# A change to a kernel

A Trainium2 kernel in raw Bass. Each change is traced through the code before it is run; then its result is given, and at the end why.

## The inputs

From the reference program:

~~~python
D_MODEL = 1024
BATCH = 1
SEQ = 512
DEPTH = 1
MEM_LEN = 256
RMS_EPS = 1e-6
RW_HEADS = 8
RW_HEAD_DIM = 64
RW_WIDTH = RW_HEADS * RW_HEAD_DIM
DECAY_LORA = 64
AAA_LORA = 64
LNX_EPS = 64e-5
L2_EPS = 1e-12
SW_HEADS = 8
SW_KV_HEADS = 2
SW_GROUP = SW_HEADS // SW_KV_HEADS
SW_HEAD_DIM = 64
SW_WIDTH = SW_HEADS * SW_HEAD_DIM
SW_KV_WIDTH = SW_KV_HEADS * SW_HEAD_DIM
WINDOW = 128
BLOCK = 128
ROPE_THETA = 10000.0
NEG_INF = -1e30
X_HEADS = 4
X_HEAD_DIM = 128
X_WIDTH = X_HEADS * X_HEAD_DIM
N_BRANCHES = 3
IN_SPLITS = (RW_WIDTH, RW_WIDTH, RW_WIDTH, DECAY_LORA, AAA_LORA, RW_WIDTH,
             SW_WIDTH, SW_KV_WIDTH, SW_KV_WIDTH, SW_WIDTH,
             X_WIDTH, X_WIDTH,
             N_BRANCHES * D_MODEL)
IN_WIDTH = sum(IN_SPLITS)
N_MEM = 256
A_HEADS = 8
HEAD_DIM = 64
A_WIDTH = A_HEADS * HEAD_DIM
IDX_HEADS = 4
IDX_DIM = 64
TOPK_MAX = 256
Q_BLOCK = 128
B_GROUPS = 8
B_WIDTH = D_MODEL - A_WIDTH
CONV_B_WIDTH = 31
MIX_WIDTH = A_WIDTH + B_WIDTH
D_FF = 2816
def setup_inputs(seed=0):
    out = dict(first_inputs(seed))
    for name, value in second_inputs(seed + 1).items():
        if name != "x":
            out[name + "_2"] = value
    return out
def setup_inputs(seed=0):
    import zlib
    import numpy as np
    out = dict(_drawn_inputs(seed))
    spreads = {}
    factors = {'mem_norm_g': 8.0,
     'w2': 3.443,
     'a0': 2.819,
     'k_k': 3.345,
     'lnx_g': 2.698,
     'lnx_b': 8.0,
     'q_norm_g': 8.0,
     'k_norm_g': 8.0,
     'sinks': 8.0,
     'xq_norm_g': 8.0,
     'xk_norm_g': 8.0,
     'norm_mix_g_2': 3.431,
     'conv_b_b_2': 3.574,
     'ln_b_g_2': 5.698,
     'ln_b_b_2': 7.142,
     'norm_cross_g_2': 8.0,
     'norm_mem_g_2': 8.0,
     'norm_ffn_g_2': 3.988,
     'ffn_conv_b_2': 6.032,
     'norm_final_g_2': 2.952}
    for name, (base, spread) in spreads.items():
        noise = np.random.default_rng([zlib.crc32(name.encode()), seed]).standard_normal(out[name].shape)
        drawn = base * np.exp(spread * noise) if base else spread * noise
        out[name] = __import__('jax').numpy.asarray(drawn.astype(out[name].dtype))
    for name, factor in factors.items():
        out[name] = (out[name] * factor).astype(out[name].dtype)
    return out
~~~

## The kernel

This version passes the check below. Parts that the changes do not touch are left out, as marked.

~~~python
import math
from contextlib import ExitStack
import numpy as np
import concourse.bass as bass
from concourse import mybir
P = 128
T = 512
NT = T // P
D = 1024
KD = D // P
M = 256
HD = 64
# ... lines 13 to 19 left out
PB = 8
MASKED = -1e30
# ... lines 22 to 26 left out
COLS = {}
# ... lines 28 to 34 left out
    COLS[_name] = (sum(n for _, n in COLS.values()), _n)
NCOLS = sum(n for _, n in COLS.values())
# ... lines 37 to 43 left out
def constants():
# ... lines 45 to 49 left out
    row, col = i[:, None], i[None, :]
# ... lines 51 to 85 left out
    after = np.where(col > row, MASKED, 0.0)
# ... lines 87 to 90 left out
class Signal:
    def __init__(self, sem):
        self.sem, self.n = sem, 0
    def inc(self, ins):
        ins.then_inc(self.sem, 1)
        self.n += 1
def build(nc, xt, memt, mem2t, weights, cols_d, cst_d, wa2_d, pos_d, pos2_d, out_d):
# ... lines 98 to 103 left out
    with ExitStack() as ctx:
# ... lines 105 to 112 left out
        cols = sb("cols", [P, NCOLS])
# ... lines 114 to 131 left out
        ya, yb, yc = take(4, T), take(4, T), take(4, T)
# ... lines 133 to 138 left out
        memq = mem.rearrange("p a b -> p (a b)").rearrange("p (a b) -> p a b", a=4)
# ... lines 140 to 142 left out
        skd, sv = take(2, T), take(NT, P)
        SP, PT = take(4, T), take(2, T)
# ... lines 145 to 173 left out
        mix = take(8, T)
        q2, qi, kd, kid = take(4, T), take(2, T), take(T), take(T)
        vwi = take(NT, 68)
# ... lines 177 to 211 left out
        def col(name, i=0, n=1, of=cols):
            o, m = COLS[name]
            assert i + n <= m
            return of[:, o + i:o + i + n]
        def con(name, i=0, n=P):
            o, m = CST[name]
            return cst[:, o + i * n:o + (i + 1) * n]
        def tok(t, n=P):
            return slice(t * n, (t + 1) * n)
# ... lines 221 to 226 left out
        v_done, v_read = signal("vbank_done"), signal("vbank_read")
        a_done, a_read = signal("abank_done"), signal("abank_read")
        o_done, o_read = signal("obank_done"), signal("obank_read")
# ... lines 230 to 238 left out
        bias_ready, exp_done, p_ready, pt_ready = (signal(n) for n in ("bias_ready", "exp_done", "p_ready", "pt_ready"))
# ... lines 240 to 253 left out
        operand_ready, sum_done, sum_read, qc_ready = (signal(n) for n in (
# ... lines 255 to 296 left out
        CROSSKV = [(who, n or KD) for who, n in stage_groups("cross kv", "conv norm")]
# ... lines 298 to 308 left out
        for first in (FRONT + 5 * KD, FRONT + 6 * KD, FRONT + 4 * KD, FRONT + 7 * KD, *range(GLU, GLU + 4 * KD, KD),
                      *range(FRONT, FRONT + 4 * KD, KD), *range(GLU + 4 * KD, GLU + 8 * KD, KD)):
# ... lines 311 to 321 left out
        CHUNKS = []
# ... lines 323 to 329 left out
        for first in (GLU - 64, OUT2 + 32, OUT2 + 32 + 64):
# ... lines 331 to 335 left out
        for p in range(NPANEL):
            ids = source[p * PB:(p + 1) * PB]
            parts = [0] + [b for b in range(1, PB) if ids[b] != ids[b - 1] + 1 or ids[b] % PB == 0] + [PB]
# ... lines 339 to 342 left out
        for g, (_, n) in enumerate(groups):
# ... lines 344 to 351 left out
        for m, (_, a, b, at) in enumerate(CHUNKS):
            if (at + 4 * (b - a)) % PB == 0:
                last_user[at // PB] = chunk_end(m)
        def group_panel(g):
            return sum(n for _, n in groups[:g]) // PB
# ... lines 357 to 364 left out
            return bank[4:8] if n % 2 == 0 else bank[0:4]
        def halves_of(a):
            return a[:, 0:HT], a[:, HT:T]
# ... lines 368 to 385 stand in the diff
            for hd in range(4):
                for j in range(2):
                    score = [[(xq[:, hd, tok(2 * j + u_)], km[:, hd, :])] for u_ in range(2)]
                    pv = [(lambda o: o[:, 0:2 * P],
                           [(vm[:, s, tok(hd)], lambda pt, s=s: pt[:, 2 * s * P:2 * (s + 1) * P]) for s in range(2)])]
                    dst = yc[:, hd, tok(j, 2 * P)]
                    jobs.append((M, P ** -0.5, score, None, None, pv, lambda o: o[:, 0:2 * P], dst, dst))
            return jobs
        def sparse_jobs():
            jobs = []
# ... lines 396 to 411 stand in the diff
            for hd in range(4):
                for j in range(2):
                    score = [[(qc[:, 2 * hd + c, tok(2 * j + u_)], k2[:, 2 * hd + c, :]) for c in range(2)] for u_ in range(2)]
                    pv = [(lambda o, c=c: o[:, 2 * c * P:2 * (c + 1) * P],
                           [(v2[:, s, tok(2 * hd + c)], lambda pt, s=s: pt[:, 2 * s * P:2 * (s + 1) * P]) for s in range(2)])
                          for c in range(2)]
                    jobs.append((M, (2 * P) ** -0.5, score, None, None, pv,
# ... lines 419 to 427 stand in the diff
        SPLIT = 14
        POOL_TAPS = TAPS - 1 + SPLIT - 1
        def even_fills(i):
            return 1, 1, 1
        def sparse_fills(i):
            return (1, 1, 1) if i % 2 == 0 else (1, 0, 1)
        def issued(fills, i):
            return sum(sum(fills(k)) for k in range(i + 1))
        block = ctx.enter_context(nc.Block())
        @block.tensor
        def _(pe):
            mm = nc.tensor.matmul
            bufs = {"att": (SP, PT), "sq": kk, "lo": sq}
            def slot(i):
                return bufs["lo"][:, i, :] if i < 4 else bufs["sq"][:, i - 4, :]
# ... lines 443 to 552 left out
            def other_rows(last):
                pe_rows.inc(last)
                pe.wait_ge(pe_rows.sem, pe_rows.n)
            rings = {"v": (2, v_done, v_read), "a": (4, a_done, a_read), "o": (6, o_done, o_read)}
            def take_bank(kind):
                b0, done, read = rings[kind]
                n = state[kind]
                state[kind] += 1
                if n >= 2:
                    pe.wait_ge(read.sem, n - 1)
                return bank[b0 + n % 2]
            def take_pair(kind):
                _, _, read = rings[kind]
# ... lines 566 to 570 left out
            def norm_sums(ones, norms, tiles, n=T, first=0):
                for i in range(norms):
                    o = take_bank("a")
                    for c in range(tiles):
                        state["sq"] += 1
                        pe.wait_ge(sq_ready.sem, state["sq"])
                        s = slot(first + i * tiles + c)
                        last = mm(o[:, 0:n], ones, s[:, 0:n], start=c == 0, stop=c == tiles - 1)
                    a_done.inc(last)
            def norm_total():
                state["total"] += 1
                pe.wait_ge(total_ready.sem, state["total"])
                single("a", con("ones"), slot(0))
            def single(kind, lhsT, rhs, n=T):
# ... lines 585 to 606 stand in the diff
                        att["p"] += 1
                        pe.wait_ge(p_ready.sem, att["p"])
                        o = take_bank("a")
                        pbuf = bufs["att"][0][:, (att["p"] - 1) % 4]
                        for s in range(nk // P):
                            for u_ in range(U):
                                last = nc.tensor.transpose(o[:, (U * s + u_) * P:(U * s + u_ + 1) * P],
# ... lines 614 to 632 stand in the diff
                for n in range(2):
                    for c in range(KD):
                        if g == 0 and n == 0:
                            next_h()
                        last = mm(o[:, n * M:(n + 1) * M], weight(), memg[:, c, :], start=c == 0, stop=c == KD - 1)
                        if g == 1 and n == 1 and c < KD - 1:
                            h_used.inc(last)
# ... lines 640 to 644 left out
            single("a", con("ones"), mem_squares[:, 0, :], M)
            memory_keys(1)
            for n in range(4):
                for _ in dense_tokens_pairs(memg, 2, normed=n == 0):
# ... lines 649 to 652 left out
            work = stream([hs] * 12)
# ... lines 654 to 656 left out
            norm_sums(con("ones"), 2, 1)
            fill(work, 2 + 4)
            norm_sums(con("ones"), 2, 1, first=2)
            fill(work, 3 * 4)
            fill(work, 2 * 4 + 3)
            pe.wait_ge(cst_in.sem, 16)
            norm_sums(con("head_ones"), 2, 1)
            fill(work, 1 + 4 + 3)
            norm_sums(con("head_ones"), 2, 1, first=2)
            finish(work)
            work = dense_tokens_pairs(h, NT)
            fill(work, 4)
            norm_sums(con("head_ones"), 1, 1, first=4)
            finish(work)
            dense(h)
            work = stream([hs] * 20)
            pe.wait_ge(norm_applied.sem, 2 + 4 + 4)
            def decay_sums(i):
                pe.wait_ge(lora_ready.sem, 1)
                single("a", wa2[0:64, tok(i)], lwa[0:64, :])
                single("a", wa2[64:128, tok(i)], lwa[64:128, :])
# ... lines 678 to 697 stand in the diff
            gates_from = state["o"]
            n_ml = n_xx = 0
            pe.wait_ge(head_done.sem, 4)
            for t in range(NT):
                for hb in range(2):
                    it = 2 * t + hb
                    heads = [(4 * hb + j, (4 * hb + j) // 2, 64 * (j % 2)) for j in range(4)]
                    def gram(o, slot_, lhs, rhs):
                        done = []
                        for j, (hd, i, p0) in enumerate(heads):
                            at = (2 * slot_ + j // 2) * P
                            done.append(mm(o[:, j % 2, at:at + P], lhs[p0:p0 + 64, i, tok(t)], rhs[p0:p0 + 64, i, tok(t)],
                                           start=True, stop=True))
                        return done[2:]
                    def chunk_gram(o, slot_, lhs, rhs):
                        done = []
                        for j, (hd, i, p0) in enumerate(heads):
                            at = (2 * slot_ + j // 2) * C
                            for c in range(2):
                                cols_ = tok(2 * t + c, C)
                                last = mm(o[64 * c:64 * c + 64, j % 2, at:at + C], lhs[p0:p0 + 64, i, cols_], rhs[p0:p0 + 64, i, cols_],
# ... lines 719 to 721 left out
                    def chunk_products(o, lhs, rhs, n=C):
                        for j in range(4):
                            for c in range(2):
                                rows = slice(64 * c, 64 * c + 64)
# ... lines 726 to 807 left out
                for c in range(2):
# ... lines 809 to 814 left out
                    for hd in range(8):
                        i, p0 = hd // 2, 64 * (hd % 2)
# ... lines 817 to 819 left out
                    if cc < 7:
                        o = take_bank("v")
                        for hd in range(8):
                            i, p0 = hd // 2, 64 * (hd % 2)
# ... lines 824 to 830 left out
            work = stream([hs] * 8)
# ... lines 832 to 847 left out
            pe.wait_ge(v_read.sem, state["v"])
# ... lines 849 to 853 left out
            work = stream([hs] * 12)
# ... lines 855 to 862 left out
            for t in range(SEL):
                nk = (2 + t) * P
                for hd in range(4):
                    p0 = 64 * (hd % 2)
# ... lines 867 to 870 left out
            for i in range(4):
                single("v", con("rot2"), q2[:, i, :])
                fill(work)
            finish(work)
            pe.wait_ge(rope_done.sem, 6 + 8)
            pe.wait_ge(norm_applied.sem, NA + 1)
            def conv_mean():
# ... lines 878 to 880 left out
                for i in range(4):
                    last = mm(o[:, :], con("ones"), mix[:, 4 + i, :], start=i == 0, stop=i == 3)
                end_group(last)
            def conv_variance():
                o = dense_bank()
                for i in range(4):
                    pe.wait_ge(squares_ready.sem, i + 1)
                    last = mm(o[:, :], con("ones"), slot(i), start=i == 0, stop=i == 3)
                end_group(last)
            def cross_kv():
                for n in range(8):
                    yield from dense_pairs([mem2[:, c, :] for c in range(KD)], M)
# ... lines 893 to 899 stand in the diff
            for j in range(6):
                for c in range(4):
                    last = mm(bank[2 + j][:, :], weight(), mix[:, c, :], start=c == 0, stop=False)
# ... lines 903 to 906 left out
            for j in range(6):
                for c in range(4):
                    last = mm(bank[2 + j][:, :], weight(), mix[:, 4 + c, :], start=False, stop=c == 3)
                end_group(last)
            for j in range(2):
                o = dense_bank()
                for c in range(KD):
                    last = mm(o[:, :], weight(), mix[:, c, :], start=c == 0, stop=c == KD - 1)
# ... lines 915 to 918 left out
            def square_sum():
                state["total"] += 1
                pe.wait_ge(total_ready.sem, state["total"])
                sum_done.inc(mm(bank[7][:, :], con("ones"), slot(0), start=True, stop=True))
# ... lines 923 to 929 stand in the diff
            def set_begin():
                g = state["group"]
                pe.wait_ge(dense_dve.sem, reads("dve", g - 2))
                if g == start["ffn pairs"] + 1:
                    pe.wait_ge(dense_act.sem, reads("act", g))
                a, b, c, d = set_banks(g - start["ffn pairs"])
                return (a[:, 0:HT], a[:, HT:T], d[:, 0:HT], d[:, HT:T], c[:, 0:HT], b[:, 0:HT], c[:, HT:T])
            pe.wait_ge(a_read.sem, state["a"])
            for n in range(2 * (HF - 1)):
                p1, p2, p3, p4, p5, p6, p7 = set_begin()
                w = [weight() for _ in range(2 * KD)]
                sums = wsum[:, n % 2]
                def product(o, lhs, rhs):
                    for c in range(4):
                        last = mm(o, lhs(c), rhs(c), start=c == 0, stop=c == 3)
                    return last
                def summed(i):
                    pe.wait_ge(wsum_ready.sem, 4 * (SETS + n) + i + 1)
                    return lambda c: sums[:, i, tok(c)]
                product(p1, lambda c: w[c], lambda c: h[:, c, 0:HT])
                part_done.inc(product(p2, lambda c: w[4 + c], lambda c: h[:, 4 + c, 0:HT]))
# ... lines 951 to 1001 left out
        def _(act):
            fn = nc.scalar.activation
            bufs = {"att": (SP, PT), "sq": kk, "lo": sq}
# ... lines 1005 to 1022 left out
            def norm_squares(srcs, n=T, scales=None, after=None, first=0, applied=None):
                act.wait_ge(norm_applied.sem, st["norm"] if applied is None else applied)
                for i, s in enumerate(srcs, first):
                    if after is not None:
                        act.wait_ge(dense_dve.sem, after + i + 1)
# ... lines 1028 to 1046 left out
            def silu_in(dst):
                o = dense_in()
                n = st["th"]
                if n >= 2:
                    act.wait_ge(silu_done.sem, n - 1)
                do(fn(dst, o[:, :], ACT.Copy, scale=0.5))
                do(fn(thz[:, n % 2], o[:, :], ACT.Tanh, scale=0.5), th_ready)
                dense_act_inc()
                st["th"] += 1
# ... lines 1056 to 1058 left out
            def copy_dense(dst, src, **kw):
                do(fn(dst, src, ACT.Copy, **kw), dense_act)
# ... lines 1061 to 1066 left out
            def gate():
                o = dense_in()
                n = st["gate"]
                st["gate"] += 1
                if n >= 2:
                    act.wait_ge(gate_used.sem, n - 1)
                do(fn(gt[n % 2], o[:, :], ACT.Tanh, scale=0.5), dense_act)
            def read_through(reading, stage_, pairs):
                while reading["done"] < through(stage_, pairs):
# ... lines 1076 to 1082 stand in the diff
                for i in range(n + 2):
                    read_through(reading, stage_, issued(fills, i - 2))
                    if i in before:
                        before[i]()
                    if i < n:
                        nk, scale, score, mask, sinks, *_ = jobs[i]
                        st["p"] += 1
                        act.wait_ge(bias_ready.sem, st["p"])
                        s = (st["p"] - 1) % 4
                        sbuf = bufs["att"][0][:, s]
                        raw_scores = sbuf
                        if mask is None:
                            act.wait_ge(v_done.sem, v_of[i] + 1)
                            raw_scores = bank[2 + v_of[i] % 2]
                        for u_ in range(len(score)):
                            if sinks is not None:
                                do(fn(small[:, s, 6 + u_:7 + u_], sinks[:, u_:u_ + 1], ACT.Exp, bias=small[:, s, 2 + u_:3 + u_], scale=1.0))
                            do(fn(sbuf[:, u_ * nk:(u_ + 1) * nk], raw_scores[:, u_ * nk:(u_ + 1) * nk], ACT.Exp,
                                  bias=small[:, s, 2 + u_:3 + u_], scale=scale, accum_out=small[:, s, 4 + u_:5 + u_]),
                               exp_done if u_ == len(score) - 1 else act_chain)
                    if i >= 2:
                        nk, _, score, *_ = jobs[i - 2]
# ... lines 1105 to 1111 stand in the diff
                        read_through(reading, stage_, issued(fills, i - 1) + fills(i)[0])
                read_through(reading, stage_, 4 * len(stage_))
            def a_read_inc():
                act.sem_inc(a_read.sem, 1)
                a_read.n += 1
            act.dma_start(cols[:, :], cols_d).then_inc(cols_in.sem, 16)
# ... lines 1118 to 1196 left out
            before = {KK_AT: kk_squares}
            for i in range(4):
                before[DECAY_AT[i] + 1] = lambda i=i: decay_tanh(i)
# ... lines 1200 to 1206 stand in the diff
            act.wait_ge(o_read.sem, 24)
            for t in range(NT):
                for hb in range(2):
                    it = 2 * t + hb
                    read_through(reading, GATED, GATE_PAIRS * it)
                    if hb == 0:
                        if t:
                            act.wait_ge(mn_ready.sem, 2 * t)
                        for dst in (bT, aT[:, :, 0:HD], kT, vT):
                            o = a_in()
                            src = o[:, :] if len(dst.shape) == 2 else o[:, :].rearrange("p (h d) -> p h d", h=8)
                            do(fn(dst, src, ACT.Copy), tm_ready)
# ... lines 1219 to 1245 left out
            def added_squares(first):
                act.wait_ge(norm_applied.sem, st["norm"])
                for i, tile in enumerate(PAIRED):
                    act.wait_ge(x_added.sem, first + i + 1)
# ... lines 1250 to 1302 left out
            for i in range(4):
                copy_dense(q2[:, i], dense_in()[:, :])
# ... lines 1305 to 1310 left out
            def conv_squares():
                for i in range(4):
                    act.wait_ge(conv_ready.sem, 3 + i + 1)
                    do(fn(slot(i), mix[:, 4 + i, :], ACT.Square), squares_ready)
# ... lines 1315 to 1318 left out
            def conv_tanh():
                for i in range(4):
                    act.wait_ge(conv_ready.sem, 3 + 4 + i + 1)
                    do(fn(tmp[:, i], mix[:, 4 + i, :], ACT.Tanh, bias=col("ln_b_b", i, of=half), scale=col("ln_b_g", i, of=half)), conv_th)
# ... lines 1323 to 1329 stand in the diff
            act.wait_ge(norm_applied.sem, st["norm"])
            nc.scalar.preload_act_table_set("natural_log_exp_and_others")
            norm_squares([x[:, i, :] for i in range(KD)], after=reads("dve", start["w_out_2"] - 1))
# ... lines 1333 to 1336 left out
            attention(cross_jobs())
# ... lines 1338 to 1344 left out
            def copy_p1(n):
                g = start["ffn pairs"] + n
# ... lines 1347 to 1370 left out
        def _(dve):
            V = nc.vector
            bufs = {"att": (SP, PT), "sq": kk, "lo": sq}
            def slot(i):
                return bufs["lo"][:, i, :] if i < 4 else bufs["sq"][:, i - 4, :]
            def mean_square(i):
                return bb[:, i, :] if i < 4 else kk[:, 1, :]
            st = {"dense": 0, "v": 0, "gate": 0, "o": 0, "rinv": 0, "square": 0, "used": 0, "tap": 0, "att": 0, "exp": 0}
            mine = [g for g, (w, _) in enumerate(groups) if w == "dve"]
            def do(ins, sig=dve_chain):
                sig.inc(ins)
                dve.wait_ge(sig.sem, sig.n)
            def signal_now(sig):
                dve.sem_inc(sig.sem, 1)
                sig.n += 1
# ... lines 1386 to 1389 left out
            def ts1(out, a, s1, o0, sig=dve_chain):
                do(V.tensor_scalar(out, a, s1, None, o0), sig)
            def stt(out, a, s, b, o0, o1, sig=dve_chain):
# ... lines 1393 to 1401 stand in the diff
                dve.wait_ge(dense_done.sem, g + 1)
                st["dense"] += 1
                return bank[g % 2]
            def gated(j, more):
                g = mine[st["dense"]]
                n = st["gate"]
                st["gate"] += 1
# ... lines 1409 to 1411 left out
                signal_now(gate_used)
                if more:
                    tt(partial[j], partial[j], tmp[:, 2], ADD)
            def read_through(reading, stage_, pairs):
                while reading["done"] < through(stage_, pairs):
                    f = reading["todo"].pop(0)
                    if f is not None:
# ... lines 1419 to 1422 left out
            def add_square(i, last=KD - 1, of=None):
                st["square"] += 1
                dve.wait_ge(square_ready.sem, st["square"])
                if i:
                    to, part = (slot(0), slot(i)) if of is None else (of[:, 0, :], of[:, i, :])
# ... lines 1428 to 1478 left out
            def rope_query(i):
                q = memq[:, i, :]
                for u_ in range(2):
                    rotated_sine(tmp[:, 1], q, HD * u_, HD * u_)
                tt(tmp[:, 0], q, trig[:, 1], MUL)
                tt(q, tmp[:, 0], tmp[:, 1], ADD, rope_done)
            def rope_key(s):
                own = slice(HD * s, HD * s + HD)
                for u_ in range(2):
                    rotated_sine(tmp[:, 1], skn, HD * u_, HD * s)
                    tt(tmp[HD * u_:HD * u_ + HD, 0], skn[own, :], trig[own, 1], MUL)
                tt(skd[:, s, :], tmp[:, 0], tmp[:, 1], ADD, rope_done)
            def rope(dst, src):
                tt(tmp[:, 0], src, trig[:, 1], MUL)
                o = v_in()
                tt(tmp[:, 1], o[:, :], trig[:, 0], MUL, v_read)
                tt(dst, tmp[:, 0], tmp[:, 1], ADD, rope_done)
            def rope_keys():
                tt(tmp[:, 0], kraw, trig[:, 1], MUL)
                o = v_in()
                tt(tmp[:, 1], o[:, :], trig[:, 0], MUL, v_read)
# ... lines 1500 to 1515 stand in the diff
                        o3 = o[:, 0:w].rearrange("p (u n) -> p u n", u=U)
                        if mask is None:
                            do(V.reduce_max(mx, o3, AX))
                        else:
                            for u_ in range(U):
                                part = slice(u_ * nk, (u_ + 1) * nk)
                                do(V.tensor_tensor_reduce(bufs["att"][0][:, s, part], o[:, part], mask, 1.0, TAKEN, ADD, MAX,
                                                          mx[:, u_:u_ + 1]), v_read if u_ == U - 1 else dve_chain)
                        if sinks is None:
                            ts1(nb_, mx, -scale, MUL, bias_ready)
                        else:
                            stt(mx, mx, scale, sinks, MUL, MAX)
                            ts1(nb_, mx, -1.0, MUL, bias_ready)
                    if 1 <= i <= n:
                        nk, scale, score, mask, sinks, *_ = jobs[i - 1]
                        U = len(score)
# ... lines 1532 to 1538 stand in the diff
                            tt(den, den, small[:, s, 6:6 + U], ADD)
                        do(V.reciprocal(small[:, s, 8:8 + U], den))
# ... lines 1541 to 1550 stand in the diff
                        else:
                            tt(dst, o, gate, MUL, o_read)
                    if i in after:
                        after[i]()
                read_through(reading, stage_, 4 * len(stage_))
            dve.wait_ge(cols_in.sem, 16)
            ts1(half[:, :], cols[:, :], 0.5, MUL, halves)
# ... lines 1558 to 1591 left out
            for i in range(5):
                ri = rinv_refined(i)
                dst = memq[:, i, :] if i < 4 else skn
# ... lines 1595 to 1597 left out
            def shifted(n):
                dve.wait_ge(raw_ready.sem, n + 1)
                cur, prev = raw[:, n % 2, 1:T + 1], raw[:, n % 2, 0:T]
                dst, m = MIXED[n]
# ... lines 1602 to 1609 left out
            def decay_sums(i):
                assert {4 + i, i} <= set(mixed)
                dve.wait_ge(decay_th.sem, 2 * i + 1)
                half_decay = -0.5 * EXP_HALF
                ts(E[0], E[0], half_decay, half_decay, MUL, ADD)
                dve.wait_ge(cst_in.sem, 16)
                do(V.tensor_tensor_scan(E[1], con("restart", 0, T), E[0], 0.0, MUL, ADD))
                sums = E[1].rearrange("p (c t) -> p c t", t=C)
                tt(gexp[:, i, 0:7], sums[:, 0:7, C - 1], sums[:, 0:7, C // 2 - 1], SUB)
                tt(gexp[:, i, 0:7], gexp[:, i, 0:7], sums[:, 1:8, C // 2 - 1], ADD)
                tt(E[2].rearrange("p (c t) -> p c t", t=C), sums, sums[:, :, C // 2 - 1:C // 2].broadcast_to([P, T // C, C]), SUB)
                dve.wait_ge(decay_th.sem, 2 * i + 2)
                tt(E[3], E[2], E[0], SUB, decay_ready)
                ts(E[5], E[5], 0.5, 0.5, MUL, ADD)
                ts(tmp[:, 0], E[5], -1.0, col("k_a", i), ADD, MUL)
                stt(k[:, i, :], tmp[:, 0], 1.0, k[:, i, :], ADD, MUL)
                stt(E[0], r[:, i, :], col("r_k", i), k[:, i, :], MUL, MUL, rk_ready)
                tt(bb[:, i, :], kk[:, i, :], E[5], MUL)
            def decay_apply(i):
# ... lines 1629 to 1634 left out
                o = v_in()
                tt(bonus[:, i, :], o[:, :], v[:, i, :], MUL, v_read)
                signal_now(head_done)
            def first_decay():
                kk_apply()
                decay_sums(0)
            after = {}
            for i in range(4):
                after[1 + i] = lambda i=i: rope_query(i)
                after[DECAY_AT[i] + 1] = lambda i=i: decay_sums(i)
                after[DECAY_AT[i] + 2] = lambda i=i: decay_apply(i)
            for s in range(2):
                after[5 + s] = lambda s=s: rope_key(s)
            after[KK_AT + 1] = first_decay
            after[10] = lambda: dve.wait_ge(silu_done.sem, 8)
# ... lines 1650 to 1656 stand in the diff
                return a.unsqueeze(1).unsqueeze(1).broadcast_to(b22)
            def f4(a):
                return a.rearrange("p (j b t) -> p b j t", j=2, b=2)
            def product(o, slot_):
                return o[:, :, 2 * slot_ * P:2 * (slot_ + 1) * P].rearrange("p b (j t) -> p b j t", j=2)
            def v_pair():
                st["v"] += 2
                dve.wait_ge(v_done.sem, st["v"])
                return vpair
            def o_pair():
                st["o"] += 2
                dve.wait_ge(o_done.sem, st["o"])
                return opair
            incl = mask4(con("inclT"))
            def chunk4(name, i=0):
                return con(name, i, C).unsqueeze(1).unsqueeze(1).broadcast_to([P, 2, 2, C])
# ... lines 1673 to 1790 left out
            def fast_take(name, n):
# ... lines 1792 to 1794 left out
                def both(o):
# ... lines 1796 to 1899 left out
            def conv_centre():
                o = dense_in()
                for i in range(4):
                    stt(mix[:, 4 + i, :], o[:, :], -1.0 / 512, mix[:, 4 + i, :], MUL, ADD, conv_ready)
                signal_now(dense_dve)
            def conv_scale():
                ri = rinv_in(0)
                for i in range(4):
                    tt(mix[:, 4 + i, :], mix[:, 4 + i, :], ri, MUL, conv_ready)
            def conv_gate():
                for i in range(4):
                    dve.wait_ge(conv_th.sem, i + 1)
                    ts(mix[:, 4 + i, :], mix[:, 4 + i, :], col("ln_b_g", i, of=half), col("ln_b_b", i, of=half), MUL, ADD)
# ... lines 1913 to 1919 stand in the diff
            conv_gate()
            for j in range(KD):
                add_tile(j, 1.0, 6)
# ... lines 1923 to 1931 left out
            for n in range(FAST):
                fast_take("cross q", n)
                for c in range(2):
                    tt(qc[:, n + 4 * c, :], tmp[:, c], ri, MUL, qc_ready)
                if n + 2 < FAST:
                    fast_weights("cross q", n + 2)
            signal_now(norm_applied)
            after = {i: (lambda i=i: fast_weights("cross o", i // 4, [i % 4])) for i in range(8)}
# ... lines 1940 to 1961 left out
            def pair_sums(n):
                if n >= 2:
                    dve.wait_ge(dense_done.sem, start["ffn pairs"] + n - 1)
# ... lines 1965 to 1967 left out
            def chunk_sums(m):
                j, k0, k1, at = CHUNKS[m]
# ... lines 1970 to 1973 left out
                elif m % 2 == 0:
                    dve.wait_ge(dense_done.sem, start["ffn pairs"] + 2 * (HF - 1) - 1 + m // 2)
# ... lines 1976 to 1979 left out
            def take_products(c11, c12_c21, c22):
# ... lines 1981 to 1984 left out
                def both(o):
# ... lines 1986 to 2035 left out
            dve.wait_ge(dense_act.sem, reads("act", start["ffn pairs"] - 1))
# ... lines 2037 to 2074 left out
        def _(pool):
# ... lines 2076 to 2079 left out
            dst = [y[:, n] for y in (yc, yb, ya) for n in range(4)]
# ... lines 2081 to 2114 left out
        def _(sp):
# ... lines 2116 to 2128 left out
def kernel(**inputs):
# ... lines 2130 to 2144 left out
    parts = [blocks(a["w_mem_kv"][0]), w_in[17:23], w_in[27:31], w_in[23:27], w_in[31:35]]
# ... lines 2146 to 2163 left out
    cols = np.zeros((P, NCOLS), np.float32)
# ... lines 2165 to 2204 left out
~~~

## The check

Each version is built for the chip and then run in the instruction-level simulator with its race detector on. The run must end, and the outputs must be finite and agree with the reference within bounds. A version can fail by a data race, a semaphore race, a deadlock, NaN or inf, wrong values, a read of memory that it has not written, or a refusal by the build. The simulator fills memory that was never written with NaN and refuses most reads of bytes that still belong to an earlier tile.

## Change 1, to the kernel above

~~~diff
--- before.py
+++ after.py
@@ -368,18 +368,20 @@
         def window_jobs():
             jobs = []
             for b in range(NT):
-                for pair in range(4):
-                    kv = pair // 2
-                    k0 = max(b - 1, 0) * P
-                    nk = (b + 1) * P - k0
-                    score = [[(memq[64 * u_:64 * u_ + 64, pair, tok(b)], skd[64 * u_:64 * u_ + 64, kv, k0:k0 + nk])]
-                             for u_ in range(2)]
-                    pv = [(lambda o, u_=u_: o[64 * u_:64 * u_ + 64, 0:P],
-                           [(sv[:, k0 // P + s, kv * HD:kv * HD + HD], lambda pt, s=s, u_=u_: pt[:, (2 * s + u_) * P:(2 * s + u_ + 1) * P])
-                            for s in range(nk // P)]) for u_ in range(2)]
-                    mask = con("causal", 1) if b == 0 else con("band", 0, 2 * P)
-                    jobs.append((nk, HD ** -0.5, score, mask, col("sinks", 2 * pair, 2), pv,
-                                 lambda o: o[:, 0:P], yb[:, pair, tok(b)], yb[:, pair, tok(b)]))
+                k0 = max(b - 1, 0) * P
+                nk = (b + 1) * P - k0
+                for kv in range(2):
+                    for u_ in range(2):
+                        rows, pairs = slice(64 * u_, 64 * u_ + 64), slice(2 * kv, 2 * kv + 2)
+                        score = [[(memq[rows, 2 * kv + i, tok(b)], skd[rows, kv, k0:k0 + nk])] for i in range(2)]
+                        pv = [(lambda o, rows=rows: o[rows, 0:2 * P],
+                               [(sv[:, k0 // P + s, kv * HD:kv * HD + HD], lambda pt, s=s: pt[:, 2 * s * P:2 * (s + 1) * P])
+                                for s in range(nk // P)])]
+                        mask = con("causal", 1) if b == 0 else con("band", 0, 2 * P)
+                        head = COLS["sinks"][0] + 4 * kv + u_
+                        jobs.append((nk, HD ** -0.5, score, mask, cols[:, head:head + 3:2], pv,
+                                     lambda o, rows=rows: o[rows, 0:2 * P].rearrange("p (i t) -> p i t", i=2),
+                                     yb[rows, pairs, tok(b)], yb[rows, pairs, tok(b)]))
             return jobs
         def memory_jobs():
             jobs = []
@@ -396,16 +398,16 @@
             for b in range(NT):
                 nk = (b + 1) * P
                 mask = con("causal", 1) if b == 0 else sel[:, b - 1, 0:nk]
-                for pair in range(4):
-                    for us in ([0, 1],) if b < 2 else ([0], [1]):
-                        score = [[(q2[64 * u_:64 * u_ + 64, pair, tok(b)], kd[64 * u_:64 * u_ + 64, 0:nk])] for u_ in us]
-                        n = len(us)
-                        pv = [(lambda o, u_=u_: o[64 * u_:64 * u_ + 64, 0:P],
-                               [(vwi[:, s, 0:HD], lambda pt, s=s, i=i, n=n: pt[:, (n * s + i) * P:(n * s + i + 1) * P])
-                                for s in range(nk // P)]) for i, u_ in enumerate(us)]
-                        lo, hi = 64 * us[0], 64 * us[-1] + 64
-                        jobs.append((nk, HD ** -0.5, score, mask, None, pv, lambda o, lo=lo, hi=hi: o[lo:hi, 0:P],
-                                     mix[lo:hi, pair, tok(b)], None))
+                n = 2 if b < 2 else 1
+                for p0 in range(0, 4, n):
+                    for u_ in range(2):
+                        rows, pairs = slice(64 * u_, 64 * u_ + 64), slice(p0, p0 + n)
+                        score = [[(q2[rows, p0 + i, tok(b)], kd[rows, 0:nk])] for i in range(n)]
+                        pv = [(lambda o, rows=rows, n=n: o[rows, 0:n * P],
+                               [(vwi[:, s, 0:HD], lambda pt, s=s, n=n: pt[:, n * s * P:n * (s + 1) * P]) for s in range(nk // P)])]
+                        jobs.append((nk, HD ** -0.5, score, mask, None, pv,
+                                     lambda o, rows=rows, n=n: o[rows, 0:n * P].rearrange("p (i t) -> p i t", i=n),
+                                     mix[rows, pairs, tok(b)], None))
             return jobs
         def cross_jobs():
             jobs = []
@@ -419,9 +421,19 @@
                                  lambda o: o[:, :].rearrange("p (c t) -> p c t", c=2),
                                  oc[:, 2 * hd:2 * hd + 2, tok(j, 2 * P)], None))
             return jobs
+        def paired_with(j, first):
+            return j >= first and (j - first) % 2 == 0
+        def scored_in(i, n, first):
+            return [j for j in (i,) if j < min(n, first)] + [j for j in (i, i + 1) if paired_with(i, first) and j < n]
+        def weighed_in(i, n, first):
+            return [j for j in (i - 3,) if 0 <= j < first and j < n] + [
+                j for j in (i - 4, i - 3) if paired_with(i - 4, first) and j < n]
+        def taken_in(i, n, first):
+            return [j for j in (i - 4,) if 0 <= j < first and j < n] + [
+                j for j in (i - 5, i - 4) if paired_with(i - 5, first) and j < n]
         v_of_jobs = []
         KK_AT = 13
-        DECAY_AT = (13, 16, 19, 22)
+        DECAY_AT = (13, 17, 19, 22)
         MIXED = [(lwa, 12)] + [(k[:, i, :], 4 + i) for i in range(4)] + [
             (dst[:, i, :], m + i) for i in range(4) for dst, m in ((r, 0), (v, 8))]
         GATE_PAIRS = 12
@@ -585,22 +597,41 @@
                 o = take_bank(kind)
                 rings[kind][1].inc(mm(o[:, 0:n], lhsT, rhs, start=True, stop=True))
             att = {"p": 0, "pt": 0}
-            def attention(jobs, work=iter(()), fills=even_fills, inject={}):
+            def attention(jobs, work=iter(()), fills=even_fills, inject={}, first=99):
                 n = len(jobs)
                 v_of = []
                 v_of_jobs.append(v_of)
-                for i in range(n + 3):
-                    if i < n:
-                        nk, _, score, *_ = jobs[i]
+                def scores(js):
+                    lists, lasts = [], []
+                    for j in js:
+                        nk, _, score, *_ = jobs[j]
                         v_of.append(state["v"])
                         o = take_bank("v")
-                        for u_, parts in enumerate(score):
-                            if u_ and parts[0][0].base_partition() != score[0][0][0].base_partition():
-                                other_rows(last)
-                            for c, (a, b) in enumerate(parts):
-                                last = mm(o[:, u_ * nk:(u_ + 1) * nk], a, b, start=c == 0, stop=c == len(parts) - 1)
+                        lists.append([(o[:, u_ * nk:(u_ + 1) * nk], a, b, c == 0, c == len(parts) - 1)
+                                      for u_, parts in enumerate(score) for c, (a, b) in enumerate(parts)])
+                    for both in zip(*lists):
+                        lasts = [mm(to, a, b, start=s, stop=e) for to, a, b, s, e in both]
+                    for last in lasts:
                         v_done.inc(last)
+                def weighed(js):
+                    lists, lasts = [], []
+                    for j in js:
+                        att["pt"] += 1
+                        pe.wait_ge(pt_ready.sem, att["pt"])
+                        o = take_bank("o")
+                        pt = bufs["att"][1][:, (att["pt"] - 1) % 2]
+                        lists.append([(view(o), vs, ps(pt), s == 0, s == len(parts) - 1)
+                                      for view, parts in jobs[j][5] for s, (vs, ps) in enumerate(parts)])
+                    for both in zip(*lists):
+                        lasts = [mm(to, a, b, start=s, stop=e) for to, a, b, s, e in both]
+                    for last in lasts:
+                        o_done.inc(last)
+                for i in range(n + 3):
+                    ready = weighed_in(i, n, first)
+                    scores(scored_in(i, n, first))
                     fill(work, fills(i)[0])
+                    if len(ready) == 2:
+                        weighed(ready)
                     if 2 <= i <= n + 1:
                         nk, _, score, *_ = jobs[i - 2]
                         U = len(score)
@@ -614,19 +645,11 @@
                                                            pbuf[:, u_ * nk + s * P:u_ * nk + (s + 1) * P], con("ident"))
                         a_done.inc(last)
                     fill(work, fills(i)[1])
-                    if i >= 3:
-                        pv = jobs[i - 3][5]
-                        att["pt"] += 1
-                        pe.wait_ge(pt_ready.sem, att["pt"])
-                        o = take_bank("o")
-                        pt = bufs["att"][1][:, (att["pt"] - 1) % 2]
-                        for view, parts in pv:
-                            for s, (vs, ps) in enumerate(parts):
-                                last = mm(view(o), vs, ps(pt), start=s == 0, stop=s == len(parts) - 1)
-                        o_done.inc(last)
+                    if len(ready) == 1:
+                        weighed(ready)
                     fill(work, fills(i)[2])
-                    if i in inject:
-                        inject[i]()
+                    for f in inject.get(i, ()):
+                        f()
             hs = [h[:, c, :] for c in range(KD)]
             def memory_keys(g):
                 o = dense_bank()
@@ -678,20 +701,21 @@
             def bonus_sum(i):
                 pe.wait_ge(rk_ready.sem, i + 1)
                 single("v", con("head_ones"), E[0])
-            inject = {}
+            inject = {i: [] for i in range(99)}
             for i in range(4):
-                inject[DECAY_AT[i]] = lambda i=i: decay_sums(i)
-                inject[DECAY_AT[i] + 2] = lambda i=i: bonus_sum(i)
+                inject[DECAY_AT[i] + 2].append(lambda i=i: bonus_sum(i))
+                if i:
+                    inject[DECAY_AT[i]].append(lambda i=i: decay_sums(i))
             def rotated():
                 pe.wait_ge(rope_done.sem, 6)
             def first_decay():
                 norm_sums(con("head_ones"), 4, 1)
                 decay_sums(0)
-            inject[7] = rotated
+            inject[7].append(rotated)
             assert KK_AT == DECAY_AT[0]
-            inject[KK_AT] = first_decay
+            inject[KK_AT].append(first_decay)
             pe.wait_ge(wa2_in.sem, 16)
-            attention(memory_jobs() + window_jobs(), work, inject=inject)
+            attention(memory_jobs() + window_jobs(), work, inject=inject, first=8)
             finish(work)
             ybs, ycs = ([y[:, c, :] for c in range(4)] for y in (yb, yc))
             work = stream([hs, ybs, hs, ycs] * len(GATES))
@@ -893,7 +917,7 @@
                 for n in range(8):
                     yield from dense_tokens_pairs(mem2, 2)
             work = cross_kv()
-            attention(sparse_jobs(), work, sparse_fills, {26: conv_mean})
+            attention(sparse_jobs(), work, sparse_fills, {26: [conv_mean]}, first=0)
             pe.wait_ge(o_read.sem, state["o"])
             pe.wait_ge(v_read.sem, state["v"])
             pe.wait_ge(a_read.sem, state["a"])
@@ -923,7 +947,7 @@
             fast_stage("cross q", h, h_tiles, h_tiles, {0: square_sum})
             pe.wait_ge(dense_dve.sem, reads("dve", start["cross o"] - 2))
             pe.wait_ge(qc_ready.sem, 4)
-            attention(cross_jobs(), inject={1: lambda: pe.wait_ge(qc_ready.sem, 8)})
+            attention(cross_jobs(), inject={1: [lambda: pe.wait_ge(qc_ready.sem, 8)]})
             fast_stage("cross o", oc, lambda: pe.wait_ge(o_read.sem, state["o"] - 4), lambda: pe.wait_ge(o_read.sem, state["o"]))
             dense_scaled(PAIRED)
             dense(h)
@@ -1076,7 +1100,7 @@
                     if stage_[reading["done"]][0] == "act":
                         reading["todo"].pop(0)()
                     reading["done"] += 1
-            def attention(jobs, stage_=(), todo=(), fills=even_fills, before={}):
+            def attention(jobs, stage_=(), todo=(), fills=even_fills, before={}, first=99):
                 n = len(jobs)
                 v_of = v_of_jobs.pop(0)
                 reading = {"done": 0, "todo": list(todo)}
@@ -1105,7 +1129,7 @@
                         o = a_in()
                         st["pt"] += 1
                         if st["pt"] > 2:
-                            act.wait_ge(o_done.sem, st["pt"] - 2)
+                            act.wait_ge(o_done.sem, st["pt"] - 2 + (i >= 4 and paired_with(i - 4, first)))
                         w = len(score) * nk
                         do(fn(bufs["att"][1][:, (st["pt"] - 1) % 2, 0:w], o[:, 0:w], ACT.Copy), pt_ready)
                         a_read_inc()
@@ -1200,7 +1224,7 @@
                 before[DECAY_AT[i] + 2] = lambda i=i: decay_exps(i)
             attention(memory_jobs() + window_jobs(), FILL1,
                       [lambda n=n: silu_in(yb[:, n]) for n in range(4)] + [lambda n=n: raw_tile(n) for n in range(1, 13)] +
-                      [lambda n=n: silu_in(ya[:, n]) for n in range(4)], before=before)
+                      [lambda n=n: silu_in(ya[:, n]) for n in range(4)], before=before, first=8)
             act.wait_ge(head_done.sem, 4)
             act.wait_ge(silu_done.sem, 12)
             reading = {"done": 0, "todo": [gate] * (2 * len(GATES))}
@@ -1323,7 +1347,7 @@
             attention(sparse_jobs(), CROSSKV,
                       [lambda n=n: copy_dense(k2[:, n, :], dense_in()[:, 0:M]) for n in range(8)] +
                       [lambda n=n: copy_dense(v2[:, :, tok(n)], dense_in()[:, 0:M].rearrange("p (s d) -> p s d", s=2)) for n in range(8)],
-                      sparse_fills)
+                      sparse_fills, first=0)
             conv_squares()
             conv_rinv()
             conv_tanh()
@@ -1393,9 +1417,9 @@
                 do(V.scalar_tensor_tensor(out=out, in0=a, scalar=s, in1=b, op0=o0, op1=o1), sig)
             def copy(out, a, sig=dve_chain):
                 do(V.tensor_copy(out, a), sig)
-            def v_in():
+            def v_in(later=0):
                 st["v"] += 1
-                dve.wait_ge(v_done.sem, st["v"])
+                dve.wait_ge(v_done.sem, st["v"] + later)
                 return bank[2 + (st["v"] - 1) % 2]
             def dense_in():
                 g = mine[st["dense"]]
@@ -1500,16 +1524,19 @@
                 for dst, rows in ((kid, slice(64, 128)), (kd, slice(0, 64))):
                     for u_ in range(2):
                         tt(dst[64 * u_:64 * u_ + 64, :], tmp[rows, 0], tmp[rows, 1], ADD, rope_done if u_ else dve_chain)
-            def attention(jobs, stage_=(), todo=(), fills=even_fills, after={}):
+            def attention(jobs, stage_=(), todo=(), fills=even_fills, after={}, first=99):
                 n = len(jobs)
                 reading = {"done": 0, "todo": list(todo)}
                 for i in range(n + 4):
                     read_through(reading, stage_, issued(fills, i - 2))
+                    if i == first and i:
+                        dve.wait_ge(exp_done.sem, st["att"])
+                        signal_now(v_read)
                     if i < n:
                         nk, scale, score, mask, sinks, *_ = jobs[i]
                         U = len(score)
                         w = U * nk
-                        o = v_in()
+                        o = v_in(paired_with(i, first))
                         s = st["att"] % 4
                         st["att"] += 1
                         mx, nb_ = small[:, s, 0:U], small[:, s, 2:2 + U]
@@ -1532,7 +1559,7 @@
                         s = st["exp"] % 4
                         st["exp"] += 1
                         dve.wait_ge(exp_done.sem, st["exp"])
-                        if mask is None:
+                        if mask is None and i != first:
                             signal_now(v_read)
                         den = small[:, s, 4:4 + U]
                         if sinks is not None:
@@ -1541,10 +1568,10 @@
                         for u_ in range(U):
                             pb = bufs["att"][0][:, s, u_ * nk:(u_ + 1) * nk]
                             ts1(pb, pb, small[:, s, 8 + u_:9 + u_], MUL, p_ready if u_ == U - 1 else dve_chain)
-                    if i >= 4:
-                        _, _, _, _, _, _, view, dst, gate = jobs[i - 4]
+                    for j in taken_in(i, n, first):
+                        _, _, _, _, _, _, view, dst, gate = jobs[j]
                         st["o"] += 1
-                        dve.wait_ge(o_done.sem, st["o"])
+                        dve.wait_ge(o_done.sem, st["o"] + paired_with(j, first))
                         o = view(bank[6 + (st["o"] - 1) % 2])
                         if gate is None:
                             copy(dst, o, o_read)
@@ -1650,7 +1677,7 @@
             shifted(0)
             dve.wait_ge(silu_done.sem, 4)
             attention(memory_jobs() + window_jobs(), FILL1, [None] * 4 + [lambda n=n: shifted(n) for n in range(1, 13)] + [None] * 4,
-                      after=after)
+                      after=after, first=8)
             reading = {"done": 0, "todo": gated_todo(GATES)}
             b22 = [P, 2, 2, P]
             def mask4(a):
@@ -1913,7 +1940,7 @@
                     stt(mix[:, 4 + i, :], tmp[:, i], 1.0, mix[:, 4 + i, :], ADD, MUL, mix_ready)
             after = {t: (lambda t=t: selected(t)) for t in range(SEL)}
             after.update({i: (lambda i=i: conv_taps(4 if i < 16 else 3)) for i in range(SEL, 25)})
-            attention(sparse_jobs(), CROSSKV, [None] * 16, sparse_fills, after)
+            attention(sparse_jobs(), CROSSKV, [None] * 16, sparse_fills, after, first=0)
             assert st["tap"] >= len(rest)
             conv_centre()
             conv_scale()
~~~

### Trace

1. Hunks in order.
- `window_jobs`/`sparse_jobs`: a job holds one row half and one or two pairs. Touches memq, skd, q2, kd, sv, vwi, sinks, yb, mix.
- `paired_with`, `scored_in`, `weighed_in`, `taken_in`: new. `DECAY_AT[1]` goes 16 to 17.
- PE `attention`: scores and PV issued in pairs (banks 2/3 and 6/7), `other_rows` gone, PV placed before the transposes when paired.
- `inject`: becomes lists. The callers pass first=8, 0 or 99.
- ACT: the `o_done` wait gains one.
- DVE: `v_in(later)`, an early `v_read` at `i == first`, `taken_in`.

2. Job counts. Window: 4·2·2 = 16, plus 8 memory jobs = 24, as before. Sparse: b<2 gives 2·2 = 4 each, b≥2 gives 4·2 = 8 each, 8+16 = 24. Both pair starts (8 and 0) are even, so every pair is complete. `v_of` still gets 24 entries.

3. Shapes and heads. Scores: U=2 with nk≤256 gives 512 fp32 columns; U=1 with nk 384 or 512 also fits, so each is one bank. PT holds (s,i) at `(U*s+u_)*P`; the rhs `2*s*P:2*(s+1)*P` is both heads of key tile s. Sinks: pair 2kv+i, half u_ is head 4kv+2i+u_; `head:head+3:2` gives heads 4kv+u_ and 4kv+u_+2, ending at most at column 8 of 8. The view [64,2,128] matches `yb[rows, pairs, tok(b)]`, and both start at partition 0 or 64.

4. Could two row tiles write one bank, now that `other_rows` is gone? Jobs 8 and 9 take neighbouring ring entries, hence different banks; inside one job both matmuls use the same rows. The next pair waits in `take_bank` for the bank's read. The Trainium skill's PSUM page faults different row tiles only inside one bank, so this closes. PV writes rows 0:64 of one bank and 64:128 of the other, each with its own `start` in its own bank.

5. v counts. Pair i, i+1 is issued at PE i; ring entry n waits `v_read >= n-1`, so the second member needs job i-1 read, which DVE does early in its iteration i-1. DVE at the first member waits count+1, hence both increments. At 8, job 9 needs job 7's `v_read`, formerly signalled after job 8's `v_in`. The new `dve.wait_ge(exp_done.sem, st["att"])` is 8 (job 7's exp, ACT iteration 7), then it signals before `v_in`; `i != first` drops the later duplicate. No cycle, no double increment. In sparse, `and i` blocks the branch.

6. Can injected v products fall out of order? PE issues i, i+1, then inject[i]; DVE does job i, after[i], job i+1. A bonus at an even pair start would be swapped. Bonus slots are 15, 19, 21, 24: three odd, and 24 is past the last job. The old 18 would have broken this; 17 moves it to 19. `after` keys 14, 18, 20, 23 and 15, 19, 21, 24 do not collide apart from the intended override at 14. Jobs 20 and 21 at PE 20 need bonus 1 read in DVE after[19], whose inputs are PE inject[19] and ACT before[19]; both come earlier.

7. inject[19] holds two calls. Loop i=1 appends bonus 1 there, loop i=2 appends decay 2, so E[0] is read by bonus 1 before the a products whose completion precedes ACT's next tanh. The tensor page states that matmuls complete in program order. The body of `decay_tanh` is left out. DVE's E[5] read in after[18] precedes `bias_ready` of job 19, which ACT awaits before iteration 20. Bonus 1 needs `rk_ready` 2 from after[18], fed by ACT before[18] from PE 17: no cycle.

8. PV schedule. Job 7 goes at PE 10, pair (8,9) at PE 12, pair (22,23) at PE 26, the last of range(27). DVE takes 7 at 11, (8,9) at 13, (22,23) at 27, the last of range(28). Pair (8,9) waits for reads through job 7: DVE 11, done in time. A middle pair (14,15) at PE 18 waits for (12,13), taken at DVE 17, which needs PE 16. This closes. DVE's first take waits count+1, so it never reads one bank on the other's increment.

9. PT has two slots. ACT 12 copies job 10 into job 8's slot: pt=11, wait 9+1=10, jobs 0..9 weighed. PE 12 weighs before it transposes job 10, and needs PT of job 9, copied at ACT 11. ACT 13 waits 10, already met. No overwrite, no cycle. In sparse the earlier o history is left out, but the transposes' a count already follows that PV on PE.

10. SP has four slots. DVE writes job 9's slot, last used by job 5; PE transposed job 5 at iteration 7, before issuing scores 8 and 9 at iteration 8, and DVE waits on those scores. For general even i, job i+1 reuses i-3, transposed at PE i-1. This is exactly enough. A job's transposes are ordered by `p_ready`, from DVE one iteration earlier.

11. Fills. A dense group begun at PE i needs pairs up to about 3i-2 read; ACT's end of iteration i-1 reaches 3(i-1)+1 = 3i-2. Sparse with even i: B issued before, need B-2, have B-1; odd: need B-3, have B-3 or more. ACT i-1 needs nothing from PE i, so there is no cycle.

12. First reads. Window scores start at PE 8, after `rotated` at 7 waits for `rope_done` 6. The yb gates are covered by after[10] (`silu_done` 8), and the first take is at 13. Sparse masks are selected in after[0..2], before job 4 uses sel 0. conv_mean at 26 stays in range. Cross uses first=99: the old order, with its inject wrapped in a list.

13. Weighing. No fault is met. The riskiest access is job i+1's write into SP slot (i+1)%4, closed by the v_done wait on scores issued after PE i-1's transposes; next is E[0] at inject[19], closed by list order and matmul completion order. The residual risk sits in the omitted decay bodies. The forecast is that it passes.

Verdict before the run: it passes the check (chance of passing: 80 in 100).

### Result

The version passed the check. It also gave the right result on a Trainium2 chip.

## Why change 1 passed

A near version deadlocked:

~~~text
DeadlockException: Deadlock detected!
simulate(): machine quiescent with 35 timeline(s) still parked — deadlock:
  core 0 I-13257: parked on SemWait { wait: SyncWait { sync_type: semaphore, id: 142, ant_name: Some("th_ready"), wait_mode: sem_ge_imm, wait_value: Some(9), wait_reg: None }, receive_overhead_ns: 35 }
  core 0 I-13622: parked on SemWait { wait: SyncWait { sync_type: semaphore, id: 116, ant_name: Some("dense_done"), wait_mode: sem_ge_imm, wait_value: Some(28), wait_reg: None }, receive_overhead_ns: 0 }
[cut]
~~~

From that version to this one:

~~~diff
--- before.py
+++ after.py
@@ -1530,4 +1530,7 @@
                 for i in range(n + 4):
                     read_through(reading, stage_, issued(fills, i - 2))
+                    if i == first and i:
+                        dve.wait_ge(exp_done.sem, st["att"])
+                        signal_now(v_read)
                     if i < n:
                         nk, scale, score, mask, sinks, *_ = jobs[i]
@@ -1557,5 +1560,5 @@
                         st["exp"] += 1
                         dve.wait_ge(exp_done.sem, st["exp"])
-                        if mask is None:
+                        if mask is None and i != first:
                             signal_now(v_read)
                         den = small[:, s, 4:4 + U]
~~~

The weak spot is the switch from single to paired jobs at 8. PE's `scores` calls `take_bank("v")` for jobs 8 and 9 before either matmul. Job 9 reuses job 7's bank, so it waits for job 7's `v_read`. DVE's `v_in(paired_with(i, first))` at iteration 8 waits for `v_done` of both jobs.

Job 7 is a memory job with `mask is None`, so its `v_read` normally comes in the `1 <= i <= n` part of iteration 8, behind that `v_in`. That closes a circle: PE needs job 7's read, and DVE needs job 9's scores first.

The passing version waits `exp_done` for `st["att"]`, 8 there, and signals `v_read` before `v_in`. ACT gives the eighth `exp_done` at its iteration 7, needing nothing from PE 8. `i != first` keeps the count single.

The near version lacks exactly these lines and deadlocked. Its message shows waits on `th_ready` 9 and `dense_done` 28, with the rest cut, so it does not name the v wait. These are likely downstream: PE stopped in attention, and the ninth silu belongs to `ya`, filled late. The deciding rule comes from the code: a ring's wait must not depend on a signal queued behind its own result.

The trace in hindsight. The forecast was right. Step 5 decided it: it named job 9's need for job 7's `v_read`, the value 8, the early signal and the dropped duplicate, which is the very deadlock of the near version. Step 6 also found why decay slot 1 moved to 17. Step 13 ranked the SP slot as riskiest, while the near run shows step 5's place broke. Step 7 rested on the omitted `decay_tanh` body, and step 9 noted that the sparse `o` history is left out. The pass and the correct chip result settle both doubts for this version as built.

To carry over. When a loop starts issuing two jobs at once over a two-bank ring, trace the first paired trip after single ones: check that the consumer releases the previous job's bank before it waits for the second new result, and releases it only once.
